# A change to a kernel

A Trainium2 kernel in raw Bass. Each change is traced through the code before it is run; then its result is given, and at the end why.

## The inputs

From the reference program:

~~~python
D_MODEL = 1024
BATCH = 1
SEQ = 256
DEPTH = 2
CHUNK = 64
N_MIXERS = 2
LRU_WIDTH = D_MODEL
LRU_BLOCKS = 8
LRU_BLOCK = LRU_WIDTH // LRU_BLOCKS
CONV_WIDTH = 4
LRU_C = 8.0
FOX_HEADS = 16
FOX_HEAD_DIM = D_MODEL // FOX_HEADS
Q_BLOCK = 2 * CHUNK
D_FF = 7 * D_MODEL // 2
N_EXPERTS = 8
TOP_K = 2
RMS_EPS = 1e-6
N_LRU = (DEPTH + 1) // 2
N_FOX = DEPTH // 2
N_DENSE = (DEPTH + 1) // 2
N_MOE = DEPTH // 2
kernel_name = "hybrid_rglru_fox_moe_trunk"
_drawn_inputs = setup_inputs
def setup_inputs(seed: int = 0) -> dict:
    key = jax.random.key(seed)
    ks = jax.random.split(key, 24)
    f32 = jnp.float32
    nrm = lambda k, shape, s: jax.random.normal(k, shape, f32) * s
    D = D_MODEL
    u = jax.random.uniform(ks[8], (N_LRU, LRU_WIDTH), f32, minval=0.9, maxval=0.999)
    a0 = u ** (1.0 / LRU_C)
    log_lambda = jnp.log(a0) - jnp.log1p(-a0)
    return {
        "x": nrm(ks[0], (BATCH, SEQ, D), 1.0),
        "norm_mix": 1.0 + nrm(ks[1], (DEPTH, D), 0.01),
        "norm_ffn": 1.0 + nrm(ks[2], (DEPTH, D), 0.01),
        "lru_w_in": nrm(ks[3], (N_LRU, D, 2 * LRU_WIDTH), D ** -0.5),
        "lru_conv_w": nrm(ks[4], (N_LRU, CONV_WIDTH, LRU_WIDTH), CONV_WIDTH ** -0.5),
        "lru_conv_b": nrm(ks[5], (N_LRU, LRU_WIDTH), 0.01),
        "lru_w_a": nrm(ks[6], (N_LRU, LRU_BLOCKS, LRU_BLOCK, LRU_BLOCK), LRU_BLOCK ** -0.5),
        "lru_b_a": nrm(ks[7], (N_LRU, LRU_WIDTH), 0.01),
        "lru_w_x": nrm(ks[9], (N_LRU, LRU_BLOCKS, LRU_BLOCK, LRU_BLOCK), LRU_BLOCK ** -0.5),
        "lru_b_x": nrm(ks[10], (N_LRU, LRU_WIDTH), 0.01),
        "lru_log_lambda": log_lambda,
        "lru_w_out": nrm(ks[11], (N_LRU, LRU_WIDTH, D), LRU_WIDTH ** -0.5),
        "fox_w_in": nrm(ks[12], (N_FOX, D, 4 * D + FOX_HEADS), D ** -0.5),
        "fox_b_f": jax.random.uniform(ks[13], (N_FOX, FOX_HEADS), f32, minval=1.0, maxval=6.0),
        "fox_q_gain": 1.0 + nrm(ks[14], (N_FOX, FOX_HEAD_DIM), 0.01),
        "fox_k_gain": 1.0 + nrm(ks[15], (N_FOX, FOX_HEAD_DIM), 0.01),
        "fox_w_out": nrm(ks[16], (N_FOX, D, D), D ** -0.5),
        "ffn_w_gate": nrm(ks[17], (N_DENSE, D, D_FF), D ** -0.5),
        "ffn_w_up": nrm(ks[18], (N_DENSE, D, D_FF), D ** -0.5),
        "ffn_w_down": nrm(ks[19], (N_DENSE, D_FF, D), D_FF ** -0.5),
        "moe_router": nrm(ks[20], (N_MOE, D, N_EXPERTS), D ** -0.5),
        "moe_w_gate": nrm(ks[21], (N_MOE, N_EXPERTS, D, D_FF), D ** -0.5),
        "moe_w_up": nrm(ks[22], (N_MOE, N_EXPERTS, D, D_FF), D ** -0.5),
        "moe_w_down": nrm(ks[23], (N_MOE, N_EXPERTS, D_FF, D), D_FF ** -0.5),
    }
def setup_inputs(seed=0):
    import zlib
    import numpy as np
    out = dict(_drawn_inputs(seed))
    spreads = {}
    factors = {'lru_b_a': 8.0, 'lru_b_x': 4.031, 'fox_q_gain': 4.012, 'fox_k_gain': 4.042}
    for name, (base, spread) in spreads.items():
        noise = np.random.default_rng([zlib.crc32(name.encode()), seed]).standard_normal(out[name].shape)
        drawn = base * np.exp(spread * noise) if base else spread * noise
        out[name] = __import__('jax').numpy.asarray(drawn.astype(out[name].dtype))
    for name, factor in factors.items():
        out[name] = (out[name] * factor).astype(out[name].dtype)
    return out
~~~

## The kernel

This version passes the check below. Parts that the changes do not touch are left out, as marked.

~~~python
from contextlib import ExitStack
import concourse.bass as bass
from concourse import mybir
P = 128
D = 1024
KT = D // P
T = 256
TT = T // P
F = 3584
CW = 512
UK = 4
FC = F // CW
H = 16
HD = D // H
E = 8
CONV = 4
LRU_C = 8.0
# ... lines 18 to 23 left out
N_IN = 8
N_FFN = N_IN + 4
# ... lines 26 to 41 left out
    return EARLY.index(m) if (b is None or isinstance(b, int)) and m in EARLY else None
# ... lines 43 to 49 left out
def hybrid_trunk(nc, x, norm_mix, norm_ffn, lru_w_in, lru_conv_w, lru_conv_b, lru_w_a, lru_b_a, lru_w_x, lru_b_x,
                 lru_log_lambda, lru_w_out, fox_w_in, fox_b_f, fox_q_gain, fox_k_gain, fox_w_out, ffn_w_gate,
                 ffn_w_up, ffn_w_down, moe_router, moe_w_gate, moe_w_up, moe_w_down, out):
    with ExitStack() as ctx:
        def sem(name):
            return ctx.enter_context(nc.semaphore(name))
        def sb(name, shape, dt=F32, where=None):
            return (where or ctx).enter_context(nc.sbuf_tensor(name, shape, dt))
        ps = ctx.enter_context(nc.psum_tensor("ps", [P, 8, CW], F32))
        raw = sb("raw", [P, RR, UK, CW])
        whi = sb("whi", [P, HR, UK, CW], F32R)
        wlo = sb("wlo", [P, HR, UK, CW], F32R)
# ... lines 62 to 65 left out
        hT_hi = sb("hT_hi", [P, KT, T], F32R)
        hT_lo = sb("hT_lo", [P, KT, T], F32R)
# ... lines 68 to 73 left out
        head_row = sb("head_row", [P, H], F32R)
        iota = sb("iota", [P, P])
        par_rows = sb("par_rows", [96, P])
        par = sb("par", [P, 96])
        ss = sb("ss", [P, 8])
        ssh = sb("ssh", [P, 2, 2, TT])
        ms = sb("ms", [P, 8])
# ... lines 81 to 86 stand in the diff
        wf2 = sb("wf2", [P, KT, 2 * H], F32R)
        bf = sb("bf", [P, H])
        qkg = sb("qkg", [P, 2])
        fx = sb("fx", [P, 8, TT, H])
        nF = sb("nF", [P, TT, H])
        nFT = sb("nFT", [P, T], F32R)
        ssq = sb("ssq", [P, 3, TT * 8])
# ... lines 94 to 96 left out
        rw = sb("rw", [P, KT, E])
        rw2 = sb("rw2", [P, KT, 2 * E], F32R)
        cnt = sb("cnt", [P, 2])
        nblk_i = sb("nblk_i", [P, 1], I32)
        with ExitStack() as a1:
            xpad = sb("xpad", [P, KT, CONV - 1 + T], where=a1)
            xc = sb("xc", [P, KT, T], where=a1)
            rg = sb("rg", [P, KT, T], where=a1)
            gi = sb("gi", [P, KT, T], where=a1)
            av = sb("av", [P, KT, T], where=a1)
            yb = sb("yb", [P, KT, T], where=a1)
            wax = yb[:].rearrange("p k t -> p (k t)").rearrange("p (g c j) -> p g c j", g=2, c=KT)
            lt = sb("lt", [P, 6, 8], where=a1)
# ... lines 110 to 113 left out
        with ExitStack() as a3:
            qT_hi = sb("qT_hi", [P, KT, T], F32R, where=a3)
            qT_lo = sb("qT_lo", [P, KT, T], F32R, where=a3)
# ... lines 117 to 120 left out
            with ExitStack() as k3:
                kT_hi = sb("kT_hi", [P, KT, T], F32R, where=k3)
                kT_lo = sb("kT_lo", [P, KT, T], F32R, where=k3)
            with ExitStack() as g3:
                sg = [sb("sg_a", [P, TT, CW], where=g3)]
                sb("kT_hi_rest", [P, KT // 2, T], where=g3)
                sg.append(sb("sg_b", [P, TT, CW], where=g3))
        with ExitStack() as a4:
# ... lines 129 to 136 left out
            S = sb("S", [P, TT, P], F32R, where=a4)
# ... lines 138 to 140 left out
            early_b = sb("early_b", [P, UK, CW], where=a4)
# ... lines 142 to 146 left out
        qf = xpad[:, :, 0:T]
        early = [rows3[:, 0:UK * CW].rearrange("p (k n) -> p k n", k=UK), early_b[:]]
        hTf_hi, hTf_lo = (h[:].rearrange("p k t -> p (k t)") for h in (hT_hi, hT_lo))
# ... lines 150 to 156 left out
        lo_done = sem("lo_done")
        used = sem("used")
        x_in, par_in, wax_in, small_in, gb_in = (sem(s) for s in ("x_in", "par_in", "wax_in", "small_in", "gb_in"))
        consts, pow_done, gx_done = sem("consts"), sem("pow_done"), sem("gx_done")
        par_T, xn_T, gate_r, gate_i, f_mm, f_cum, f_T, qk_T, scored, probs_T, pv_done, o_T, routed, slotted = (
            sem(s) for s in ("par_T", "xn_T", "gate_r", "gate_i", "f_mm", "f_cum", "f_T", "qk_T", "scored",
                             "probs_T", "pv_done", "o_T", "routed", "slotted"))
        sumsq, h_hi, lam_exp, small_hi, xp_in, gelu, sig_r, sig_i, a_exp, th_done, mult_done, z_hi = (
            sem(s) for s in ("sumsq", "h_hi", "lam_exp", "small_hi", "xp_in", "gelu", "sig_r", "sig_i", "a_exp",
                             "th_done", "mult_done", "z_hi"))
# ... lines 167 to 169 left out
        chain, par_done, ms_done, xn_done, h_lo, conv_done, lam_neg, lam_done, small_lo, m2_done, z_done, z_lo = (
            sem(s) for s in ("chain", "par_done", "ms_done", "xn_done", "h_lo", "conv_done", "lam_neg", "lam_done",
                             "small_lo", "m2_done", "z_done", "z_lo"))
# ... lines 173 to 184 left out
        def unit_of(w, rows, col):
            return w[rows * P:(rows + UK) * P, col * CW:(col + 1) * CW].rearrange("(k p) n -> p k n", p=P)
        def swiglu_units(gate, up, dn):
            def d(c):
                return [(dn, c * UK, j) for j in range(2)]
            for c in range(FC):
                yield from [(gate, 0, c), (gate, UK, c), (up, 0, c), (up, UK, c)]
                if c:
                    yield from d(c - 1)
            yield from d(FC - 1)
        def front_units():
# ... lines 196 to 203 stand in the diff
                for rows in (0, UK):
                    yield fox_w_in[0], rows, col
            for rows in (0, UK):
                for col in (0, 1):
                    yield fox_w_out[0], rows, col
        expert_w = [w.rearrange("a e d f -> (a e) d f") for w in (moe_w_gate, moe_w_up, moe_w_down)]
        def rows_of(w):
            return w.rearrange("a (c p) -> (a c) p", p=P)
        par_loads = [(par_rows[r0:r0 + n, :], src) for r0, n, src in (
            (PAR_CONVW, 32, rows_of(lru_conv_w[0])), (PAR_CONVB, 8, rows_of(lru_conv_b)),
            (PAR_BA, 8, rows_of(lru_b_a)), (PAR_BX, 8, rows_of(lru_b_x)), (PAR_LAM, 8, rows_of(lru_log_lambda)),
# ... lines 215 to 217 left out
        def _(sp):
# ... lines 219 to 222 left out
            for n, (w, rows, col) in enumerate(front_units()):
                if n >= RR:
                    sp.wait_ge(lo_done, n - RR + 1)
                sp.dma_start(raw[:, n % RR], unit_of(w, rows, col)).then_inc(landed[n % RR], 16)
# ... lines 227 to 230 left out
            def expert_load(i, b, e):
                w, rows, col = units[i]
                src = w[bass.ds(e, 1), rows * P:(rows + UK) * P, col * CW:(col + 1) * CW].rearrange(
# ... lines 234 to 270 left out
        def _(pool):
# ... lines 272 to 290 left out
            rms_pow(0)
            pool.dma_start(wf[:], fox_w_in[0][:, 4 * D:4 * D + H].rearrange("(k p) h -> p k h", p=P)
                           ).then_inc(small_in, 16)
            pool.dma_start(rw[:], moe_router[0].rearrange("(k p) e -> p k e", p=P)).then_inc(small_in, 16)
            pool.dma_start(bf[:], fox_b_f[0].partition_broadcast(P)).then_inc(small_in, 16)
            for half in range(2):
# ... lines 297 to 306 stand in the diff
                pool.wait_ge(ssq_done, 2 * cc + 2)
                pool.tensor_tensor(ssq[:, 2], ssq[:, 1], mhalf[:], ALU.pow).then_inc(pow_done, 1)
                pool.wait_ge(pow_done, 3 + 2 * cc + 1)
                pool.tensor_tensor(ssq[:, 2].rearrange("p (t h) -> p t h", t=TT),
                                   ssq[:, 2].rearrange("p (t h) -> p t h", t=TT),
                                   rstd[:, 4:6].unsqueeze(2).to_broadcast([P, TT, 8]), ALU.mult).then_inc(pow_done, 1)
# ... lines 313 to 323 left out
        def _(act):
            nxt = [0]
            def hi_to(n, b=None):
                first = 0 if b is None else N_MOE
                last = N_MOE + HR - 1 if b is None else N_MOE + FFN_UNITS - 1
                while first + nxt[0] <= min(first + n, last):
                    m = first + nxt[0]
                    n_early = early_at(m, b)
                    if n_early is not None:
                        src = early[n_early]
                        act.wait_ge(early_in[n_early], 16)
                    else:
                        pos = raw_place(m, b)[0]
                        src = raw[:, pos % RR]
                        act.wait_ge(landed[pos % RR], at(16 * (pos // RR + 1), 16 * FFN_UNITS // RR, b))
                    if m >= HR:
                        act.wait_ge(used, at(m - HR + 1, FFN_UNITS, b))
                    nc.scalar.activation(whi[:, m % HR], src, ACT.Copy).then_inc(hi_done, 1)
                    nxt[0] += 1
# ... lines 343 to 347 left out
            def stream_squares(r, half):
                for t in range(TT):
                    act.wait_ge(x_done, 2 * r - 1 + half)
                    act.wait_ge(sumsq, 4 * r - 6 + 2 * half + t)
                    nc.scalar.activation(junk[:, 0:CW], X[:, t, half * CW:(half + 1) * CW], ACT.Square,
                                         accum_out=ssh[:, r % 2, half, t:t + 1]).then_inc(sumsq, 1)
            def transposed_hi(r):
                for k in range(KT):
                    act.wait_ge(xn_T, 4 * r + k // 2 + 1)
                    nc.scalar.activation(hT_hi[:, k], ps[:, k // 2, (k % 2) * T:(k % 2 + 1) * T], ACT.Copy,
                                         scale=par[:, GAIN[r] + k:GAIN[r] + k + 1]).then_inc(h_hi, 1)
# ... lines 359 to 362 left out
            hi_to(0)
            act.wait_ge(par_done, 1)
            transposed_hi(0)
            hi_to(2)
            act.wait_ge(lam_neg, 1)
            nc.scalar.activation(lt[:, 1], lt[:, 0], ACT.Exp).then_inc(lam_exp, 1)
            for ch in range(2):
                hi_to(2 * ch + 3)
                act.wait_ge(used, 2 * ch + 2)
                for i in range(2):
# ... lines 373 to 406 stand in the diff
            nc.scalar.activation(rw2[:, :, 0:E], rw[:], ACT.Copy).then_inc(small_hi, 1)
            hi_to(N_FFN + 1)
            act.wait_ge(x_done, 2)
            squares(1)
            transposed_hi(1)
            for c in range(FC):
                hi_to(N_FFN + base(c) + 3)
                act.wait_ge(used, N_FFN + base(c) + 2)
# ... lines 415 to 418 left out
                hi_to(N_FFN + base(c) + 6)
                act.wait_ge(f_act, c + 1)
                nc.scalar.activation(fT_hi[:, c % 2], sil[:], ACT.Copy).then_inc(f_ahi, 1)
            hi_to(N_FOX + 1)
# ... lines 423 to 425 left out
            for cc in range(5):
                m = N_FOX + 2 * cc + 1
                bank = 2 * (cc % 4)
                hi_to(m + 2)
                act.wait_ge(used, m + 1)
                both = ps[:, bank:bank + 2].rearrange("p b n -> p (b n)")
# ... lines 432 to 437 left out
                else:
                    for t in range(TT):
                        nc.scalar.activation(V_hi[:, t, 0:CW], ps[:, bank + t], ACT.Copy,
                                             scale=rstd[:, 4 + t:5 + t]).then_inc(v_hi, 1)
                if cc == 0:
                    act.wait_ge(f_neg, 1)
                    nc.scalar.activation(fx[:, 2], fx[:, 1], ACT.Exp).then_inc(f_exp, 1)
                if cc == 4:
                    act.wait_ge(f_T, 1)
                    nc.scalar.activation(nFT[0:H, :], ps[0:H, 4, 0:T], ACT.Copy).then_inc(fT_hi_done, 1)
                if 1 <= cc <= 4:
                    q = cc - 1
                    dst = (qT_hi if q < 2 else kT_hi)[:, 4 * (q % 2):4 * (q % 2) + 4]
                    act.wait_ge(qk_T, q + 1)
                    nc.scalar.activation(dst.rearrange("p c t -> p (c t)"),
                                         ps[:, 2 * q:2 * q + 2].rearrange("p b n -> p (b n)"), ACT.Copy,
                                         scale=qkg[:, q // 2:q // 2 + 1]).then_inc(qk_hi, 1)
            def exps(i):
                a = 3 * (i % 2)
                act.wait_ge(nmax, 2 * i + 2)
                for j in range(4):
                    nc.scalar.activation(probs[i % 2][:, j], ps[:, a, j * P:(j + 1) * P], ACT.Exp,
                                         bias=nm[:, i, j:j + 1], accum_out=sm[:, i, j:j + 1]).then_inc(exped, 1)
                for j in range(4):
                    nc.scalar.activation(probs[i % 2][:, 4 + 2 * j:6 + 2 * j].rearrange("p a k -> p (a k)"),
                                         ps[:, a + 1 + j // 2, (j % 2) * T:(j % 2 + 1) * T], ACT.Exp,
                                         bias=nm[:, i, 4 + j:5 + j], accum_out=sm[:, i, 4 + j:5 + j]
                                         ).then_inc(exped, 1)
            def probs_hi(*rounds):
                for r in rounds:
# ... lines 468 to 470 left out
                    nc.scalar.activation(pT_hi[:, r % 2].rearrange("p a k -> p (a k)"),
                                         ps[:, 3 * (r // 3 % 2) + r % 3], ACT.Copy).then_inc(pT_hi_done, 1)
            def late_values_hi():
                act.wait_ge(used, N_FOX + 14)
                for t in range(TT):
                    nc.scalar.activation(V_hi[:, t, CW:D], ps[:, 6 + t], ACT.Copy, scale=rstd[:, 4 + t:5 + t]
                                         ).then_inc(v_hi, 1)
            def gate_sigmoid(half):
                act.wait_ge(used, N_FOX + 12 + 4 * half)
                for t in range(TT):
                    nc.scalar.activation(sg[half][:, t], ps[:, 6 + t], ACT.Sigmoid, scale=rstd[:, 4 + t:5 + t]
                                         ).then_inc(g_sig, 1)
            def outputs_T_hi(*rounds):
                for r in rounds:
                    act.wait_ge(o_T, r + 1)
                    nc.scalar.activation(qT_hi[:, 2 * r:2 * r + 2].rearrange("p k t -> p (k t)"), ps[:, O_BANKS[r]],
                                         ACT.Copy).then_inc(o_hi, 1)
            hi_to(N_FOX + 12)
            exps(0)
            hi_to(N_FOX + 13)
# ... lines 491 to 495 left out
            hi_to(N_FOX + 14)
            probs_hi(3, 4)
            hi_to(N_FOX + 15)
# ... lines 499 to 502 left out
            hi_to(N_FOXOUT)
# ... lines 504 to 507 left out
            hi_to(N_FOXOUT + 1)
            probs_hi(11)
            gate_sigmoid(1)
            hi_to(N_FOXOUT + 3)
            outputs_T_hi(2, 3)
            hi_to(N_MOE + 1)
# ... lines 514 to 516 left out
            hi_to(N_MOE + 2)
            for t in range(TT):
                act.wait_ge(hn_done, t + 1)
                nc.scalar.activation(hn_hi[:, t], hn[:, t], ACT.Copy).then_inc(hn_hi_done, 1)
            act.wait_ge(w_diff, 1)
            nc.scalar.activation(tv[:, 3], tv[:, 2], ACT.Exp).then_inc(w_exp, 1)
            def gathered_hi(b):
                act.wait_ge(m_gat, at(1, 2, b))
                nc.scalar.activation(xg_hi[:].rearrange("p k s -> p (k s)"),
                                     ps[:, 2:4].rearrange("p b n -> p (b n)"), ACT.Copy).then_inc(m_xh, 1)
            nc.scalar.activation(junk[:, 0:2], junk[:, 0:2], ACT.Copy).then_inc(m_silu, 1)
            def y_to_hi(b):
                act.wait_ge(used, at(N_MOE, FFN_UNITS, b))
                nc.scalar.activation(y_hi[:], ps[:, 0:2].rearrange("p b n -> p (b n)"), ACT.Copy).then_inc(m_yhi, 1)
            def act_T_hi(b, c):
                act.wait_ge(m_T, at(c + 1, FC, b))
                nc.scalar.activation(aT_hi[:, c % 2].rearrange("p a s -> p (a s)"), ps[:, 6], ACT.Copy
                                     ).then_inc(m_thi, 1)
            def expert_block(b, converted, first=False):
                nxt[0] = converted
                hi_to(1, b)
# ... lines 538 to 540 left out
                for c in range(FC):
                    if c == 1:
                        hi_to(6, b)
                        act.wait_ge(m_TS, at(1, 1, b))
                        nc.scalar.activation(ST[:], ps[:, 7, 0:T], ACT.Copy).then_inc(m_ST, 1)
                        act_T_hi(b, 0)
                    hi_to(base(c) + 3, b)
                    act.wait_ge(used, at(N_MOE + base(c) + 2, FFN_UNITS, b))
                    act.wait_ge(m_act, at(max(c, 1), FC, b))
                    nc.scalar.activation(gt[:, c % 2], ps[:, 4 + c % 2], ACT.Silu).then_inc(m_silu, 1)
                    if c:
                        hi_to(base(c) + 6, b)
                        act_T_hi(b, c)
                hi_to(FFN_UNITS - 1, b)
# ... lines 555 to 559 left out
            for j in range(2):
                act.wait_ge(used, at(N_MOE - 1 + j, FFN_UNITS, nblk))
                nc.scalar.activation(y_hi[:, j * CW:(j + 1) * CW], ps[:, j], ACT.Copy).then_inc(m_yhi, 1)
        @block.tensor
        def _(pe):
            mm = nc.tensor.matmul
            def tokens_unit(m, b, src, k0, tiles, dst, first, last, steps=range(UK)):
                pe.wait_ge(lo_done, at(m + 1, FFN_UNITS, b))
                for k in steps:
                    for t in range(tiles):
                        hi, lo = src(k0 + k, t)
                        mm(dst(t), hi, whi[:, m % HR, k], start=first and k == 0, stop=False)
                        mm(dst(t), hi, wlo[:, m % HR, k], start=False, stop=False)
# ... lines 573 to 581 stand in the diff
                        wh, wl = (w[:, m % HR, k, c * P:(c + 1) * P] for w in (whi, wlo))
                        mm(dst, wh, hT_hi[:, kk], start=half == 0 and k == 0 and c % 2 == 0, stop=False,
                           skip_group_check=True)
# ... lines 585 to 591 stand in the diff
                        for t in range(TT):
                            ins = nc.tensor.transpose(ps[:, bank, k * T + t * P:k * T + (t + 1) * P],
                                                      src(t, k0 + 2 * n + k), ident[:])
                    ins.then_inc(done, 1)
            def of_xn(t, k):
                return xn[:, t, k * P:(k + 1) * P]
            def stream_transposes(count):
                for half in range(2):
                    pe.wait_ge(x_done, count + half)
                    transposes(lambda t, k: X[:, t, k * P:(k + 1) * P], xn_T, (2 * half, 2 * half + 1), UK * half)
            def of_hT(k, t):
                return hT_hi[:, k, t * P:(t + 1) * P], hT_lo[:, k, t * P:(t + 1) * P]
# ... lines 604 to 609 left out
            def lru_gates(ch):
                for g, (bank0, done, read) in enumerate(((4, gate_r, sig_r), (6, gate_i, sig_i))):
                    for i in range(4):
                        c = 4 * ch + i
                        if g == 0:
                            pe.wait_ge(conv_done, c + 1)
                        if i == 0 and ch:
                            pe.wait_ge(read, 4)
                        mm(ps[:, bank0 + i // 2, (i % 2) * T:(i % 2 + 1) * T], wax[:, g, c], xc[:, c],
                           start=i % 2 == 0, stop=True, skip_group_check=True).then_inc(done, 1)
            for n in range(8):
                if n < 2:
# ... lines 622 to 638 stand in the diff
                pe.wait_ge(f_alo, c + 1)
                for j in range(2):
                    tokens_unit(N_FFN + down(c) + j, None,
                                lambda k, t: (fT_hi[:, c % 2, k, t * P:(t + 1) * P],
                                              fT_lo[:, c % 2, k, t * P:(t + 1) * P]),
                                0, TT, lambda t: ps[:, 4 + 2 * j + t], c == 0, c == FC - 1)
            for c in range(FC):
                n = N_FFN + base(c)
                for half in range(2):
                    if c == 0:
                        pe.wait_ge(h_lo, 8 + 4 * half + 4)
                    elif half == 0:
                        pe.wait_ge(f_silu, c)
                    weights_unit(n + half, 0, half)
                if c:
                    pe.wait_ge(f_act, c)
                for half in range(2):
                    weights_unit(n + 2 + half, 2, half)
# ... lines 657 to 668 left out
            for cc in range(5):
# ... lines 670 to 673 left out
                for half in range(2):
                    if cc == 0:
                        pe.wait_ge(h_lo, 16 + 4 * half + 4)
                    tokens_unit(N_FOX + 2 * cc + half, None, of_hT, UK * half, TT,
                                lambda t: ps[:, 2 * (cc % 4) + t], half == 0, half == 1)
                if cc == 0:
                    pe.wait_ge(small_lo, 2)
                    for t in range(TT):
                        for k in range(KT):
                            hi, lo = of_hT(k, t)
                            for n, a in enumerate((hi, lo)):
                                ins = mm(ps[:, 7, t * 2 * H:(t + 1) * 2 * H], a, wf2[:, k],
                                         start=t == 0 and k == 0 and n == 0, stop=k == KT - 1 and n == 1,
# ... lines 687 to 701 left out
            def scores(i):
                s, p = i // 2, i % 2
                rows = slice(p * HD, (p + 1) * HD)
                for qt in range(TT):
                    for part in range(1 + qt):
                        bank = 3 * (i % 2) + qt + part
                        js = range(4) if qt == 0 else range(2 * part, 2 * part + 2)
                        w = (qt + 1) * P
                        for n, j in enumerate(js):
                            h = 8 * s + 2 * j + p
                            mm(ps[:, bank, n * w:(n + 1) * w], head_row[:, h:h + 1].to_broadcast([P, P]), nFT[:, 0:w],
                               start=n == 0, stop=False, skip_group_check=True)
                        mm(ps[:, bank].rearrange("p (j k) -> p j k", k=w), ident_r[:],
                           mask_r[:, T - w:T].unsqueeze(1).to_broadcast([P, CW // w, w]), start=False, stop=False,
                           skip_group_check=True)
                        for n, j in enumerate(js):
                            c = 4 * s + j
                            dst = ps[:, bank, n * w:(n + 1) * w]
                            qs = slice(qt * P, (qt + 1) * P)
                            mm(dst, qT_hi[rows, c, qs], kT_hi[rows, c, 0:w], start=False, stop=False,
                               skip_group_check=True)
                            mm(dst, qT_hi[rows, c, qs], kT_lo[rows, c, 0:w], start=False, stop=False,
                               skip_group_check=True)
                            ins = mm(dst, qT_lo[rows, c, qs], kT_hi[rows, c, 0:w], start=False, stop=True,
# ... lines 726 to 735 left out
            def values(*rounds):
                for r in rounds:
# ... lines 738 to 740 left out
                    for a in range(4):
# ... lines 742 to 745 left out
                        dst = ps[:, 3 * (i % 2), (4 * qt + j) * HD:(4 * qt + j + 1) * HD]
                        mm(dst, pT_hi[:, r % 2, a], V_hi[:, kt, vs], start=r % 3 == 0 and a == 0, stop=False,
                           skip_group_check=True)
                        mm(dst, pT_hi[:, r % 2, a], V_lo[:, kt, vs], start=False, stop=False, skip_group_check=True)
                        ins = mm(dst, pT_lo[:, r % 2, a], V_hi[:, kt, vs], start=False, stop=kt == qt,
                                 skip_group_check=True)
                    ins.then_inc(pv_done, 1)
            def fox_unit(n, *steps):
                tokens_unit(N_FOX + 10 + n, None, of_hT, UK * (n % 2), TT, lambda t: ps[:, 6 + t], n % 2 == 0,
                            n % 2 == 1, steps or range(UK))
            def gated(t, k):
                return sg[k // UK][:, t, (k % UK) * P:(k % UK + 1) * P]
            def out_unit(n, *steps):
                pe.wait_ge(o_lo, 2 * (n // 2) + 2)
                tokens_unit(N_FOXOUT + n, None,
                            lambda k, t: (qT_hi[:, k, t * P:(t + 1) * P], qT_lo[:, k, t * P:(t + 1) * P]),
                            UK * (n // 2), TT, lambda t: ps[:, X_BANKS[n % 2] + t], n // 2 == 0, n // 2 == 1,
                            steps or range(UK))
# ... lines 764 to 817 left out
            transposes(gated, o_T, O_BANKS[2:4], UK)
# ... lines 819 to 822 left out
            for k in range(KT):
                pe.wait_ge(h_lo, 24 + k + 1)
                for t in range(TT):
                    hi, lo = of_hT(k, t)
                    for n, a in enumerate((hi, lo)):
                        ins = mm(ps[:, 7, t * 2 * E:(t + 1) * 2 * E], a, rw2[:, k],
                                 start=t == 0 and k == 0 and n == 0, stop=k == KT - 1 and n == 1,
# ... lines 830 to 839 left out
            def gather(b):
                pe.wait_ge(m_S, at(1, 1, b))
                for q, h in enumerate((hn_hi, hn_lo)):
                    if q:
                        pe.wait_ge(hn_lo_done, 2)
                    for k in range(KT):
# ... lines 846 to 861 left out
            def moe_unit(b, i, src, k0, bank, first, last):
                tokens_unit(N_MOE + i, b, src, k0, 1, lambda t: ps[:, bank], first, last)
# ... lines 864 to 868 left out
            with pe.Fori(0, nblk) as b:
# ... lines 870 to 875 left out
                for c in range(FC):
# ... lines 877 to 879 left out
                    for half in range(2):
                        moe_unit(b, base(c) + half, of_xg, UK * half, 4 + c % 2, half == 0, half == 1)
                        if c == 1 and half == 0:
# ... lines 883 to 890 left out
                    for half in range(2):
                        moe_unit(b, base(c) + 2 + half, of_xg, UK * half, 2 + c % 2, half == 0, half == 1)
# ... lines 893 to 904 left out
        def _(dve):
# ... lines 906 to 911 left out
            def lo_to(n, b=None):
                first = 0 if b is None else N_MOE
                last = N_MOE + HR - 1 if b is None else N_MOE + FFN_UNITS - 1
                while first + nxt[0] <= min(first + n, last):
                    m = first + nxt[0]
                    dve.wait_ge(hi_done, at(m + 1, FFN_UNITS, b))
                    n_early = early_at(m, b)
                    src = raw[:, raw_place(m, b)[0] % RR] if n_early is None else early[n_early]
                    nc.vector.tensor_tensor(wlo[:, m % HR], src, whi[:, m % HR].bitcast(F32),
                                            ALU.subtract).then_inc(lo_done, 1)
                    nxt[0] += 1
            def mean_squares(r):
                nc.vector.tensor_tensor_reduce(xn[:, 1], X[:, 1], X[:, 1], 1.0, 0.0, ALU.mult, ALU.add,
# ... lines 925 to 927 left out
                nc.vector.tensor_scalar(ms[:, 2 * r:2 * r + 2], ss[:, 2 * r:2 * r + 2], 1.0 / D, EPS, ALU.mult, ALU.add
                                        ).then_inc(ms_done, 1)
            def stream_mean_squares(r, half):
                dve.wait_ge(sumsq, 4 * r - 4 + 2 * half)
                m = ms[:, 2 * r:2 * r + 2]
                if half == 0:
                    link(nc.vector.tensor_scalar(m, ssh[:, r % 2, 0], 1.0 / D, EPS, ALU.mult, ALU.add))
                else:
                    nc.vector.scalar_tensor_tensor(out=m, in0=ssh[:, r % 2, 1], scalar=1.0 / D, in1=m, op0=ALU.mult,
                                                   op1=ALU.add).then_inc(ms_done, 1)
# ... lines 938 to 942 left out
            def transposed_lo(r):
                for k in range(KT):
                    dve.wait_ge(h_hi, 8 * r + 2 * (k // 2) + 2)
                    nc.vector.scalar_tensor_tensor(out=hT_lo[:, k], in0=ps[:, k // 2, (k % 2) * T:(k % 2 + 1) * T],
                                                   scalar=par[:, GAIN[r] + k:GAIN[r] + k + 1],
                                                   in1=hT_hi[:, k].bitcast(F32), op0=ALU.mult, op1=ALU.subtract
                                                   ).then_inc(h_lo, 1)
            def log1p(y, tmp):
                den, s, s2 = tmp
                link(nc.vector.tensor_scalar(den, y, 2.0, None, ALU.add))
# ... lines 953 to 956 left out
                for odd in (15, 13, 11, 9, 7, 5, 3):
                    link(nc.vector.scalar_tensor_tensor(out=den, in0=den, scalar=1.0 / odd, in1=s2, op0=ALU.add,
                                                        op1=ALU.mult))
                link(nc.vector.scalar_tensor_tensor(out=den, in0=den, scalar=1.0, in1=s, op0=ALU.add, op1=ALU.mult))
                return den
            def add_to_x(bank, j):
                xj = X[:, :, j * CW:(j + 1) * CW]
                nc.vector.tensor_tensor(xj, ps[:, bank:bank + 2], xj, ALU.add).then_inc(x_done, 1)
# ... lines 965 to 969 left out
            nc.vector.tensor_copy(par[:], ps[:, 7, 0:96]).then_inc(par_done, 1)
            lo_to(0)
            dve.wait_ge(par_done, 1)
            transposed_lo(0)
            lo_to(2)
            lam = par[:, PAR_LAM:PAR_LAM + KT]
            nc.vector.scalar_tensor_tensor(out=lt[:, 0], in0=lam, scalar=-1.0, in1=lam, op0=ALU.mult, op1=ALU.min
                                           ).then_inc(lam_neg, 1)
            dve.wait_ge(lam_exp, 1)
            half_log = log1p(lt[:, 1], (lt[:, 2], lt[:, 3], lt[:, 4]))
# ... lines 980 to 987 stand in the diff
                cs = range(4 * ch, 4 * ch + 4)
                for w in range(CONV):
                    for c in cs:
                        src = xpad[:, c, w:w + T]
                        scale = par[:, PAR_CONVW + 8 * w + c:PAR_CONVW + 8 * w + c + 1]
                        if w == 0:
                            dve.wait_ge(xp_in, c // 2 + 1)
                            ins = nc.vector.tensor_scalar(xc[:, c], src, scale, par[:, PAR_CONVB + c:PAR_CONVB + c + 1],
                                                          ALU.mult, ALU.add)
                        else:
                            ins = nc.vector.scalar_tensor_tensor(out=xc[:, c], in0=src, scalar=scale, in1=xc[:, c],
                                                                 op0=ALU.mult, op1=ALU.add)
                        if w == CONV - 1:
# ... lines 1001 to 1007 stand in the diff
                nc.vector.tensor_tensor(hT_lo[:, cs], yb[:, cs], hT_hi[:, cs].bitcast(F32), ALU.subtract
# ... lines 1009 to 1034 stand in the diff
            nc.vector.tensor_tensor(head_row[:], ident[:, 0:H], ident[:, 32:32 + H], ALU.add).then_inc(const_r, 1)
            nc.vector.tensor_copy(mask_r[:], mask[:]).then_inc(const_r, 1)
# ... lines 1037 to 1044 stand in the diff
                    nc.vector.tensor_tensor(wf2[:, :, H:], wf[:], wf2[:, :, 0:H].bitcast(F32), ALU.subtract
                                            ).then_inc(small_lo, 1)
                    nc.vector.tensor_tensor(rw2[:, :, E:], rw[:], rw2[:, :, 0:E].bitcast(F32), ALU.subtract
                                            ).then_inc(small_lo, 1)
            dve.wait_ge(x_done, 2)
            mean_squares(1)
            normalise(1, 2)
            transposed_lo(1)
            for c in range(FC):
                lo_to(N_FFN + base(c) + 5)
                dve.wait_ge(used, N_FFN + base(c) + 4)
# ... lines 1056 to 1058 left out
                lo_to(N_FFN + base(c) + 6)
# ... lines 1060 to 1062 left out
            for j in range(2):
                lo_to(N_FOX + j)
                dve.wait_ge(used, N_FOX - 1 + j)
                add_to_x(4 + 2 * j, j)
            def values_to_lo(half, bank):
                dve.wait_ge(v_hi, 2 * half + 2)
                cols = slice(half * CW, (half + 1) * CW)
                for t in range(TT):
                    ins = nc.vector.scalar_tensor_tensor(out=V_lo[:, t, cols], in0=ps[:, bank + t],
# ... lines 1072 to 1081 left out
            for cc in range(5):
                m = N_FOX + 2 * cc + 1
                bank = 2 * (cc % 4)
                lo_to(m + 2)
                if cc < 4:
                    dve.wait_ge(squared, cc + 1)
                    nc.vector.tensor_reduce(ssq[:, 0], junk[:].rearrange("p (h d) -> p h d", d=HD), AX_X, ALU.add
                                            ).then_inc(ssq_done, 1)
                    dve.wait_ge(ssq_done, 2 * cc + 1)
                    for t in range(TT):
                        heads = slice(8 * t, 8 * t + 8)
                        ins = nc.vector.tensor_scalar(ssq[:, 1, heads], ssq[:, 0, heads], rms2[:, t:t + 1], EPS,
                                                      ALU.mult, ALU.add)
                    ins.then_inc(ssq_done, 1)
                else:
                    values_to_lo(0, bank)
                if cc < 4:
                    dve.wait_ge(pow_done, 3 + 2 * cc + 2)
                    nc.vector.tensor_tensor(xn[:, cc % 2].rearrange("p (h d) -> p h d", d=HD),
                                            ps[:, bank:bank + 2].rearrange("p b (h d) -> p (b h) d", d=HD),
                                            ssq[:, 2].unsqueeze(2).to_broadcast([P, TT * 8, HD]), ALU.mult
                                            ).then_inc(qn_done, 1)
                if cc == 0:
                    dve.wait_ge(f_mm, 1)
                    for part in range(2):
                        for t in range(TT):
                            c0 = (2 * t + part) * H
                            ins = nc.vector.scalar_tensor_tensor(out=fx[:, 0, t], in0=ps[:, 7, c0:c0 + H],
                                                                 scalar=rstd[:, 4 + t:5 + t],
                                                                 in1=fx[:, 0, t] if part else bf[:], op0=ALU.mult,
                                                                 op1=ALU.add)
# ... lines 1113 to 1118 left out
                    nc.vector.scalar_tensor_tensor(out=fx[:, 7], in0=half_log, scalar=-2.0, in1=fx[:, 6], op0=ALU.mult,
                                                   op1=ALU.add).then_inc(f_log, 1)
# ... lines 1121 to 1173 left out
            lo_to(N_FOX + 13)
# ... lines 1175 to 1177 left out
            lo_to(N_FOX + 14)
            outputs(0)
            probs_lo(3, 4)
            lo_to(N_FOX + 15)
# ... lines 1182 to 1186 left out
            lo_to(N_FOXOUT)
# ... lines 1188 to 1191 left out
            lo_to(N_FOXOUT + 1)
# ... lines 1193 to 1195 left out
            lo_to(N_FOXOUT + 3)
            outputs_T_lo(2, 3)
            for j in range(2):
                lo_to(N_MOE + j)
                dve.wait_ge(used, N_FOXOUT + j + 3)
                add_to_x(X_BANKS[j], j)
            rank = tk[:, 1]
            for t in range(TT):
                ins = nc.vector.tensor_scalar(rank[:, t], iota[:, 0:E], -1.0, float(E + 1), ALU.mult, ALU.add)
# ... lines 1205 to 1218 left out
            for t in range(TT):
                ins = nc.vector.scalar_tensor_tensor(out=tk[:, 0, t], in0=halves[:, t, 1], scalar=rstd[:, 6 + t:7 + t],
                                                     in1=tk[:, 10, t], op0=ALU.mult, op1=ALU.add)
# ... lines 1222 to 1231 left out
            link(nc.vector.scalar_tensor_tensor(out=tk[:, 4], in0=tk[:, 3], scalar=-BIG, in1=tk[:, 0], op0=ALU.mult,
                                                op1=ALU.add))
            pick(tk[:, 4], 1, tk[:, 5], tk[:, 6])
            nc.vector.tensor_tensor(tk[:, 9], tk[:, 3], tk[:, 6], ALU.add).then_inc(picked, 1)
# ... lines 1236 to 1251 left out
            link(nc.vector.tensor_scalar(cnt[:, 0:1], cnt[:, 1:2], float(E), None, ALU.add))
# ... lines 1253 to 1259 left out
            lo_to(N_MOE + 2)
            nc.vector.tensor_scalar(posb[:, :, E:2 * E], posb[:, :, 0:E], -float(P), None, ALU.add)
# ... lines 1262 to 1270 left out
            def one_hot(col, count):
                nc.vector.tensor_copy(pcol[:], posb[:, :, col].rearrange("p t o -> p (t o)")).then_inc(m_col, 1)
# ... lines 1273 to 1307 left out
            def expert_block(b, converted, first=False):
# ... lines 1309 to 1316 left out
                for c in range(FC):
                    lo_to(base(c) + 5, b)
                    dve.wait_ge(used, at(N_MOE + base(c) + 4, FFN_UNITS, b))
# ... lines 1320 to 1358 left out
~~~

## The check

Each version is built for the chip and then run in the instruction-level simulator with its race detector on. The run must end, and the outputs must be finite and agree with the reference within bounds. A version can fail by a data race, a semaphore race, a deadlock, NaN or inf, wrong values, a read of memory that it has not written, or a refusal by the build. The simulator fills memory that was never written with NaN and refuses most reads of bytes that still belong to an earlier tile. The race detector takes semaphore waits and drains, with what follows from them, as order. Queue order serves between TensorE's matmuls and transposes, except in the row-tile case below; on another engine it does not order a compute instruction's write after an earlier compute instruction's read, whatever the distance. It also counts as data races, when nothing orders them, two engines on one PSUM bank and 32-partition quadrant, reads included; two matmuls from different row tiles of one tiling mode into one bank and quadrant; and two Pool instructions in which different Q7 cores both read or both write the same 16 partitions, the cores being counted from each operand's start partition. A wait on an engine's compute instruction covers its earlier compute instructions. Most reads of SBUF or PSUM bytes last written under another tensor's name are refused, padding included.

## Change 1, to the kernel above

~~~diff
--- before.py
+++ after.py
@@ -81,6 +81,7 @@
         rms2 = sb("rms2", [P, TT])
         rstd = sb("rstd", [P, 8])
         mhalf = sb("mhalf", [P, H])
+        bhalf = sb("bhalf", [P, 2 * KT])
         PAR_CONVW, PAR_CONVB, PAR_BA, PAR_BX, PAR_LAM, PAR_MIX, PAR_FFN = 0, 32, 40, 48, 56, 64, 80
         GAIN = [PAR_MIX, PAR_FFN, PAR_MIX + KT, PAR_FFN + KT]
         wf = sb("wf", [P, KT, H])
@@ -196,8 +197,8 @@
             for col in (2, 3, 0, 1):
                 for rows in (0, UK):
                     yield lru_w_in[0], rows, col
-            for col in (0, 1):
-                for rows in (0, UK):
+            for rows in (0, UK):
+                for col in (0, 1):
                     yield lru_w_out[0], rows, col
             yield from swiglu_units(ffn_w_gate[0], ffn_w_up[0], ffn_w_down[0])
             for col in (0, 1, 2, 3, 4, 6, 5, 7):
@@ -297,10 +298,6 @@
                 for i, g in enumerate((fox_q_gain, fox_k_gain)):
                     pool.dma_start(qkg[half * HD:(half + 1) * HD, i:i + 1], g.rearrange("a d -> d a")
                                    ).then_inc(small_in, 16)
-            for g in range(4):
-                pool.wait_ge(sig_i, 2 * g + 2)
-                pool.tensor_tensor(gi[:, 2 * g:2 * g + 2], gi[:, 2 * g:2 * g + 2], xc[:, 2 * g:2 * g + 2],
-                                   ALU.mult).then_inc(gx_done, 1)
             rms_pow(1)
             rms_pow(2)
             for cc in range(4):
@@ -373,34 +370,46 @@
                     bank = 4 + 2 * ch + i
                     nc.scalar.activation(xpad[:, 4 * ch + 2 * i:4 * ch + 2 * i + 2, CONV - 1:],
                                          ps[:, bank].rearrange("p (c t) -> p c t", t=T), ACT.Copy).then_inc(xp_in, 1)
-            for ch in range(2):
-                hi_to(6 + ch)
-                for ready, done, dst, par0, bank0 in ((gate_r, sig_r, rg, PAR_BA, 4), (gate_i, sig_i, gi, PAR_BX, 6)):
+            def gates(ch):
+                for ready, done, dst, half, bank0 in ((gate_r, sig_r, rg, 0, 4), (gate_i, sig_i, gi, KT, 6)):
                     for i in range(4):
                         c = 4 * ch + i
                         act.wait_ge(ready, 2 * (c // 2) + 2)
                         nc.scalar.activation(dst[:, c], ps[:, bank0 + i // 2, (i % 2) * T:(i % 2 + 1) * T],
-                                             ACT.Sigmoid, bias=par[:, par0 + c:par0 + c + 1]).then_inc(done, 1)
+                                             ACT.Tanh, scale=0.5, bias=bhalf[:, half + c:half + c + 1]
+                                             ).then_inc(done, 1)
+            def decays(ch):
+                act.wait_ge(sig_r, 4 * ch + 4)
+                for c in range(4 * ch, 4 * ch + 4):
+                    nc.scalar.activation(av[:, c], rg[:, c], ACT.Exp, scale=lt[:, 4, c:c + 1], bias=lt[:, 4, c:c + 1]
+                                         ).then_inc(a_exp, 1)
+                    nc.scalar.activation(rg[:, c], rg[:, c], ACT.Tanh, scale=lt[:, 5, c:c + 1], bias=lt[:, 5, c:c + 1]
+                                         ).then_inc(th_done, 1)
+            def z_to_hi(g):
+                act.wait_ge(z_done, g + 1)
+                act.wait_ge(used, 7 + g)
+                nc.scalar.activation(hT_hi[:, 4 * g:4 * g + 4], yb[:, 4 * g:4 * g + 4], ACT.Copy).then_inc(z_hi, 1)
+            hi_to(6)
             act.wait_ge(lam_done, 2)
-            act.wait_ge(sig_r, KT)
-            for c in range(KT):
-                nc.scalar.activation(av[:, c], rg[:, c], ACT.Exp, scale=lt[:, 4, c:c + 1]).then_inc(a_exp, 1)
-                nc.scalar.activation(rg[:, c], rg[:, c], ACT.Tanh, scale=lt[:, 5, c:c + 1]).then_inc(th_done, 1)
-                if c == 3:
-                    hi_to(8)
+            gates(0)
+            decays(0)
+            hi_to(7)
+            gates(1)
+            decays(1)
+            hi_to(8)
             for g in range(2):
                 act.wait_ge(m2_done, g + 1)
-                nc.scalar.activation(qf[:, 4 * g:4 * g + 4], qf[:, 4 * g:4 * g + 4], ACT.Sqrt).then_inc(mult_done, 1)
+                nc.scalar.activation(qf[:, 4 * g:4 * g + 4], qf[:, 4 * g:4 * g + 4], ACT.Sqrt, scale=0.25
+                                     ).then_inc(mult_done, 1)
             for ch in range(2):
+                if ch:
+                    z_to_hi(0)
+                    hi_to(9)
                 act.wait_ge(used, 2 * ch + 6)
                 nc.scalar.activation(yb[:, 4 * ch:4 * ch + 4].rearrange("p c t -> p (c t)"),
                                      ps[:, 2 * ch:2 * ch + 2].rearrange("p b n -> p (b n)"),
                                      ACT.Gelu_apprx_tanh).then_inc(gelu, 1)
-            for g in range(2):
-                act.wait_ge(z_done, g + 1)
-                nc.scalar.activation(hT_hi[:, 4 * g:4 * g + 4], yb[:, 4 * g:4 * g + 4], ACT.Copy).then_inc(z_hi, 1)
-                if g == 0:
-                    hi_to(9)
+            z_to_hi(1)
             hi_to(N_FFN)
             act.wait_ge(small_in, 16 * 7)
             nc.scalar.activation(wf2[:, :, 0:H], wf[:], ACT.Copy).then_inc(small_hi, 1)
@@ -573,9 +582,9 @@
                         ins = mm(dst(t), lo, whi[:, m % HR, k], start=False, stop=last and k == UK - 1)
                     if k == UK - 1:
                         ins.then_inc(used, 1)
-            def weights_unit(m, bank, half):
+            def weights_unit(m, bank, half, columns=range(4)):
                 pe.wait_ge(lo_done, m + 1)
-                for c in range(4):
+                for c in columns:
                     dst = ps[:, bank + c // 2, (c % 2) * T:(c % 2 + 1) * T]
                     for k in range(UK):
                         kk = half * UK + k
@@ -585,7 +594,8 @@
                         mm(dst, wh, hT_lo[:, kk], start=False, stop=False, skip_group_check=True)
                         ins = mm(dst, wl, hT_hi[:, kk], start=False, stop=half == 1 and k == UK - 1,
                                  skip_group_check=True)
-                ins.then_inc(used, 1)
+                if c == 3:
+                    ins.then_inc(used, 1)
             def transposes(src, done, banks=(0, 1, 2, 3), k0=0):
                 for n, bank in enumerate(banks):
                     for k in range(2):
@@ -622,17 +632,21 @@
                     pe.wait_ge(h_lo, 4 * n + 4)
                 if n == 0:
                     pe.wait_ge(par_done, 1)
-                weights_unit(n, (4, 6, 0, 2)[n // 2], n % 2)
+                bank = (4, 6, 0, 2)[n // 2]
                 if n == 4:
+                    weights_unit(n, bank, 0, range(0, 2))
                     pe.wait_ge(wax_in, 32)
                     pe.wait_ge(xp_in, 4)
-                    for ch in range(2):
-                        lru_gates(ch)
+                    lru_gates(0)
+                    weights_unit(n, bank, 0, range(2, 4))
+                    lru_gates(1)
+                else:
+                    weights_unit(n, bank, n % 2)
             for i in range(4):
-                if i < 2:
-                    pe.wait_ge(z_lo, i + 1)
-                tokens_unit(N_IN + i, None, of_hT, UK * (i % 2), TT, lambda t: ps[:, 2 * (i // 2) + t],
-                            i % 2 == 0, i % 2 == 1)
+                if i % 2 == 0:
+                    pe.wait_ge(z_lo, i // 2 + 1)
+                tokens_unit(N_IN + i, None, of_hT, UK * (i // 2), TT, lambda t: ps[:, 2 * (i % 2) + t],
+                            i // 2 == 0, i // 2 == 1)
             pe.wait_ge(xn_done, 4)
             transposes(of_xn, xn_T)
             def ffn_down(c):
@@ -980,8 +994,9 @@
             link(nc.vector.tensor_scalar(lt[:, 3], lam, -1.0, 0.0, ALU.mult, ALU.max))
             link(nc.vector.scalar_tensor_tensor(out=lt[:, 1], in0=half_log, scalar=2.0, in1=lt[:, 3], op0=ALU.mult,
                                                 op1=ALU.add))
-            nc.vector.tensor_scalar(lt[:, 4], lt[:, 1], -LRU_C, None, ALU.mult).then_inc(lam_done, 1)
-            nc.vector.tensor_scalar(lt[:, 5], lt[:, 1], LRU_C, None, ALU.mult).then_inc(lam_done, 1)
+            nc.vector.tensor_scalar(bhalf[:], par[:, PAR_BA:PAR_BA + 2 * KT], 0.5, None, ALU.mult)
+            nc.vector.tensor_scalar(lt[:, 4], lt[:, 1], -0.5 * LRU_C, None, ALU.mult).then_inc(lam_done, 1)
+            nc.vector.tensor_scalar(lt[:, 5], lt[:, 1], 0.5 * LRU_C, None, ALU.mult).then_inc(lam_done, 1)
             dve.wait_ge(edges, 1)
             for ch in range(2):
                 lo_to(2 * ch + 3)
@@ -1001,7 +1016,7 @@
                             ins.then_inc(conv_done, 1)
                         elif c == cs[-1]:
                             link(ins)
-            lo_to(7)
+            lo_to(6)
             def z_to_lo(g):
                 cs = slice(4 * g, 4 * g + 4)
                 dve.wait_ge(z_hi, g + 1)
@@ -1009,26 +1024,29 @@
                                         ).then_inc(z_lo, 1)
             for g in range(2):
                 q = qf[:, 4 * g:4 * g + 4]
+                dve.wait_ge(sig_i, 4 * g + 4)
+                nc.vector.scalar_tensor_tensor(out=gi[:, 4 * g:4 * g + 4], in0=gi[:, 4 * g:4 * g + 4], scalar=1.0,
+                                               in1=xc[:, 4 * g:4 * g + 4], op0=ALU.add, op1=ALU.mult
+                                               ).then_inc(gx_done, 1)
                 dve.wait_ge(a_exp, 4 * g + 4)
                 link(nc.vector.tensor_tensor(q, av[:, 4 * g:4 * g + 4], av[:, 4 * g:4 * g + 4], ALU.mult))
                 dve.wait_ge(th_done, 4 * g + 4)
                 nc.vector.scalar_tensor_tensor(out=q, in0=q, scalar=1.0, in1=rg[:, 4 * g:4 * g + 4], op0=ALU.add,
                                                op1=ALU.mult).then_inc(m2_done, 1)
-                if g == 0:
-                    lo_to(8)
+                lo_to(7 + g)
             for g in range(2):
                 cs = slice(4 * g, 4 * g + 4)
                 dve.wait_ge(mult_done, g + 1)
-                dve.wait_ge(gx_done, 2 * g + 2)
+                dve.wait_ge(gx_done, g + 1)
                 link(nc.vector.tensor_tensor(gi[:, cs], qf[:, cs], gi[:, cs], ALU.mult))
                 if g == 1:
                     z_to_lo(0)
+                    lo_to(9)
                 for c in range(4 * g, 4 * g + 4):
                     ins = nc.vector.tensor_tensor_scan(xc[:, c], av[:, c], gi[:, c], 0.0, ALU.mult, ALU.add)
                 link(ins)
                 dve.wait_ge(gelu, g + 1)
                 nc.vector.tensor_tensor(yb[:, cs], xc[:, cs], yb[:, cs], ALU.mult).then_inc(z_done, 1)
-            lo_to(9)
             z_to_lo(1)
             dve.wait_ge(consts, 10)
             nc.vector.tensor_copy(ident_r[:], ident[:]).then_inc(const_r, 1)
@@ -1037,8 +1055,8 @@
             dve.wait_ge(small_in, 16 * 7)
             nc.vector.tensor_scalar(qkg[:, 0:1], qkg[:, 0:1], float(HD) ** -0.5, None, ALU.mult).then_inc(qkg_done, 1)
             for j in range(2):
-                lo_to(N_IN + 2 * j + 3)
-                dve.wait_ge(used, N_IN + 2 * j + 2)
+                lo_to(N_IN + j + 4)
+                dve.wait_ge(used, N_IN + j + 3)
                 add_to_x(2 * j, j)
                 if j == 0:
                     dve.wait_ge(small_hi, 2)
~~~

### Trace

1. Hunks in order.
- `bhalf`: new SBUF tensor [P, 16] fp32, 64 bytes per partition.
- `front_units`: the four `lru_w_out` units become (rows 0, col 0), (rows 0, col 1), (rows UK, col 0), (rows UK, col 1).
- Pool: four `gi*xc` products leave, with their `sig_i` waits and `gx_done` increments.
- ACT: gates become Tanh with `bhalf`; `gates`, `decays`, `z_to_hi`; the order of `hi_to`, Sqrt and Gelu changes (`rg`, `gi`, `av`, `qf`, `yb`, `hT_hi`; banks 0-7).
- PE: `weights_unit` takes `columns`; unit 4 is split around `lru_gates(0)`; output units use k0 `UK * (i // 2)` and banks `2 * (i % 2)`, with `z_lo` waits at i = 0 and 2.
- DVE: writes `bhalf`, rescales `lt[:, 4]` and `lt[:, 5]`, takes over the `gi` product, moves `lo_to` calls, and changes the `used` numbers before `add_to_x`.

2. `bhalf`: is it written before ACT reads it? DVE writes all 16 columns from `par[:, PAR_BA:PAR_BA + 2 * KT]` (columns 40 to 55) after `dve.wait_ge(par_done, 1)`. The write carries no increment, but two `lam_done` increments follow it on the same engine. ACT runs `act.wait_ge(lam_done, 2)` before `gates(0)`, and a wait covers earlier instructions of that engine. Index `half + c` runs over 0..7 and 8..15. As a [P, 1] bias pointer it is legal on ScalarE. Closed.

3. Arithmetic. With u = tanh(0.5x + 0.5b), sigmoid is (1+u)/2. `lt[:, 4]` is halved, so scale*u + bias gives -8·λ·r as before, and `lt[:, 5]` likewise with the other sign. `gi` becomes (u+1)*xc, twice the gated input; the Sqrt with `scale=0.25` supplies the missing half. Values agree.

4. The `gi` product on DVE. It waits `sig_i` 4 and then 8. `gates` increments `sig_i` four times per call, so both counts are met. Its reads of `xc` follow the convolution through `conv_done`, which PE waits on, then `gate_i`, then `sig_i`. The same chain orders PE's reads of `xc` before the later scan overwrites it. `gx_done` is now 1 and 2, matching `dve.wait_ge(gx_done, g + 1)`. No printed remaining Pool wait depends on the removed loop. Closed.

5. Unit 4 split. Columns 0 and 1 lie in bank 0, columns 2 and 3 in bank 1, so each bank's start at even c opens its own accumulation. Only c == 3 increments `used`, once. `lru_gates(0)` writes banks 4-7 after `xp_in` 4, when ACT has evacuated them. `lru_gates(1)` waits `sig_r` 4 and `sig_i` 4, which `gates(0)` supplies. Closed.

6. Could the new order deadlock? HR is in a left-out line; take the tightest plausible case, HR = 2. `hi_to(6)` then needs `used` 5, which unit 4 gives after `lru_gates(0)`; that needs `conv_done` 4, and no gate result from ACT. `hi_to(7)` needs `used` 6: unit 5 follows `lru_gates(1)`, which needs `gates(0)`, already issued. `hi_to(8)` needs `used` 7: unit 6 needs `lo_to(6)`, which precedes DVE's g loop. `hi_to(9)` needs `used` 8: unit 7 needs `lo_to(7)`, at the end of DVE's g = 0 trip. `z_to_hi(0)` waits `z_done` 1, which needs only `gelu` 1, issued in the ch = 0 trip. No cycle appears.

7. `hT_hi` reuse. `z_to_hi(0)` overwrites blocks 0..3 after `used` 7. The half-0 units are 0, 2, 4 and 6, and unit 6 makes `used` 7. `z_to_hi(1)` waits 8, which covers unit 7. `hT_lo` writes follow through `z_hi`. Gelu on `yb` waits `used` 6, after both calls of `lru_gates` that read the alias `wax`. Closed.

8. Output units against the weights. i = 0: k 0..3, banks 0,1. i = 1: k 0..3, banks 2,3. i = 2: k 4..7, banks 0,1. i = 3: k 4..7, banks 2,3. Starts fall at i = 0 and 1, stops at i = 2 and 3. This matches the new unit order. `add_to_x(0, 0)` waits `used` 11, which covers unit 10; j = 1 waits 12, which covers unit 11. Closed.

9. Are banks 0-3 free when the output units write them? The LRU input units 4 and 5 filled banks 0,1, and units 6 and 7 filled banks 2,3. ACT's Gelu reads `ps[:, 2 * ch:2 * ch + 2]`: banks 0,1 at ch = 0 and banks 2,3 at ch = 1.
Unit 8 waits `z_lo` 1. That follows `z_hi` 1, `z_done` 1 and `dve.wait_ge(gelu, 1)` at g = 0. Banks 0,1 are released in order.

10. Unit 9 (i = 1) writes banks 2,3. Its waits: `if i % 2 == 0: pe.wait_ge(z_lo, i // 2 + 1)` is skipped, so only `pe.wait_ge(lo_done, 10)` inside `tokens_unit` remains. Does `lo_done` 10 imply the second Gelu?
DVE makes it in `lo_to(9)`, placed at g == 1 directly after `z_to_lo(0)`, before `dve.wait_ge(gelu, 2)`. The waits before it in this trip are `mult_done` 2, `gx_done` 2, DVE's own `chain`, `z_hi` 1 and `hi_done` 10.
On ACT, both Sqrts come before the Gelu loop, and in the ch = 1 trip the order is `z_to_hi(0)`, `hi_to(9)`, `act.wait_ge(used, 8)`, then the Gelu of banks 2,3. So `z_hi` 1 and `hi_done` 10 are both incremented before that Gelu.
`used` 8 orders the Gelu after unit 7, not before unit 9. The first PE wait that includes `gelu` 2 is `z_lo` 2 at i = 2, one unit too late.

11. Could something else order the pair? Unit 10 needs hi conversion 10, which ACT issues after the Gelu, but unit 9 needs only conversion 9. Before the change, the bank 2,3 units came after i = 1 had waited `z_lo` 2, which contained `gelu` 2; the reordering removed that. PE's own queue order does not bind ACT. Typical timing may let the Gelu finish during `lo_to(9)` and unit 8, but no semaphore says so. Unit 9's first matmul has `start=True` and overwrites what the Gelu may still be reading. The Trainium skill's PSUM page says engines must be guarded per bank and quadrant, reads included, and that the hardware does not arbitrate.

12. Remaining places: `decays` reads `rg[:, c]` with Exp and then overwrites it in place with Tanh on ACT with no wait between the two. If it counts, it is the same class of fault; the finding does not rest on it. `lo_to(12)` and `lo_to(13)` before `add_to_x` are fed by `hi_to(N_FFN)` and `hi_to(N_FFN + 1)`, so no stall.

13. Weighing: the arithmetic, counts and indices close, and no cycle was found. The unordered pair is certain on every schedule: ACT's second Gelu reads PSUM banks 2,3 while PE's unit 9 writes them, with no wait chain from one to the other. The forecast is a data race on those banks.

Verdict before the run: it fails with a data race (chance of passing: 4 in 100).

### Result

The version failed with a data race.

~~~text
PsumBankConflict: PSUM bank conflict (core 0): PE WRITE(ps) and the earlier Activation READ(ps) both use PSUM bank 2, partitions 0-31, and nothing orders them: the earlier instruction is Activation instruction #65 and engine PE is only synchronized with Activation instructions through #64.
Prior Instruction I-1049 : ACT Activation wait:S[used]>=8 out=[dt.float32@yb_set+1024:[[2048, 128], [1, 1024]]] in=[dt.float32@ps_set+1024:[[4096, 128], [1, 1024]], 0, 1, 0] func=ActivationFunctionType.Gelu_apprx_tanh  update:S[gelu]++1
Current Instruction I-2436 :  PE Matmult wait:S[lo_done]>=10 out=[dt.float32@ps_set+1024:[[4096, 128], [1, 512]]] in=[dt.float32r@whi_set:[[6144, 128], [1, 512]], dt.float32r@hT_hi_set:[[2048, 128], [1, 128]]] start_tensor_calc=True stop_tensor_calc=False tile_size=(128, 128) tile_position=(0, 0) 
~~~

## Trying a fix

Step 10 found this fault: Activation instruction #65 is the Gelu with `used` >= 8 reading banks 2 and 3, and I-2436 is unit 9's first matmul, holding only `lo_done` >= 10. A repair can make unit 9 wait for `gelu` 2; unit 8 needs none.

~~~diff
--- before.py
+++ after.py
@@ -646,4 +646,6 @@
                 if i % 2 == 0:
                     pe.wait_ge(z_lo, i // 2 + 1)
+                elif i == 1:
+                    pe.wait_ge(gelu, 2)
                 tokens_unit(N_IN + i, None, of_hT, UK * (i // 2), TT, lambda t: ps[:, 2 * (i % 2) + t],
                             i // 2 == 0, i // 2 == 1)
~~~

`gelu` 2 is the completion of the second Gelu, so both banks are released before unit 9. The new risk is a deadlock: that Gelu needs `z_done` 1, hi conversion 9 and `used` 8. The message's `whi` row of 6144 elements gives HR = 3, so conversion 9 needs only `used` 7. None depends on unit 9. A fault hidden behind the first one is the remaining risk, chiefly in left-out lines. Chance of passing: 88 in 100.

The patched version passed the check.

The run bears out the cure: unit 9 now starts after the read it raced with, and the added wait made no deadlock (the patched version was not run on a chip). It gives up only the overlap of unit 9 with that read, and the reordered units stay. Issuing ACT's `hi_to(9)` after the Gelu of the ch = 1 trip would also bring that read under `lo_done` 10; no run tested this.

## Why change 1 failed

A matmul's write to a PSUM bank must be ordered, by waits or drains and what follows from them, after the other engines' earlier accesses to the quadrants that it writes, reads included. Before the change that wait was already `z_lo` 1 at i = 0, ahead of the first unit in banks 2 and 3, since ACT ran both Gelus before the copy that increments `z_hi` to 1; the change put `z_to_hi(0)` ahead of the second Gelu.

The rule comes from the check, which counts reads. The Trainium skill's PSUM page adds the chip side: an overlap raises `PSUM_COLLISION`, and colliding reads mostly get wrong data. The failing version risks that on a chip, depending on timing.

The trace in hindsight. The forecast before the first run was right, and step 10 decided it.

Step 6 is false in "`z_done` 1, which needs only `gelu` 1": DVE also waits `mult_done` 1 and `gx_done` 1, both supplied earlier, so its conclusion holds. Its HR = 2 was a guess over a left-out line; the message's step of 6144 over 4 × 512 gives HR = 3.

Step 13 goes too far in saying that the Gelu certainly reads the banks "while" unit 9 writes them: only the missing order is certain, and the overlap depends on timing, as step 11 allows.

Step 12's in-place `rg` pair, Exp then Tanh, also stands in the kernel before the change and in the patched version, and both passed, so the simulator did not object to it. That says nothing about the chip.

To carry over. When matmuls are reordered over PSUM banks, recheck for each bank's first write which wait puts it after the other engines' last accesses to the same quadrants of that bank, reads included. A wait for the operands' conversion may be satisfied before that read is issued.
